# Placement of the staging buffer for the attention output's low half in the transposed store path

A Trainium2 kernel in raw Bass, reviewed for correctness before it was run.

## The reference

~~~python
import jax, jax.numpy as jnp
from jax import lax
import numpy as np
D_MODEL = 1024
BATCH = 1
SEQ = 2048
DEPTH = 1
DEC_BATCH = 1
DEC_SEQ = 32
PAST_LEN = 1024
CHUNK = 64
MIX_WIDTH = D_MODEL
SB_WIDTH = MIX_WIDTH // 2
SB_HEAD_DIM = 64
SB_HEADS = SB_WIDTH // SB_HEAD_DIM
POOL_WIDTH = MIX_WIDTH - SB_WIDTH
POOL_WINDOWS = (2, 4, 8, 16)
POOL_GROUPS = len(POOL_WINDOWS)
POOL_GC = POOL_WIDTH // POOL_GROUPS
POOL_HIST = max(POOL_WINDOWS) - 1
IN_WIDTH = 3 * SB_WIDTH + POOL_WIDTH
D_FF = -(-8 * D_MODEL // (3 * 256)) * 256
Q_BLOCK = 128
ALPHA = (2 * DEPTH) ** 0.25
BETA = (8 * DEPTH) ** -0.25
LN_EPS = 1e-5
kernel_name = "stickbreak_pool_hybrid_stream_step"
def _layer_norm(x, g, b):
    xf = x.astype(jnp.float32)
    mu = jnp.mean(xf, axis=-1, keepdims=True)
    var = jnp.mean(jnp.square(xf - mu), axis=-1, keepdims=True)
    return ((xf - mu) * lax.rsqrt(var + LN_EPS) * g.astype(jnp.float32) + b.astype(jnp.float32)).astype(x.dtype)
def _sb_block(qb, qpos, k, v, kpos):
    z = jnp.einsum('bqhd,bkhd->bhqk', qb.astype(jnp.float32), k.astype(jnp.float32)) * (SB_HEAD_DIM ** -0.5)
    mask = kpos[None, :] < qpos[:, None]
    log_beta = jax.nn.log_sigmoid(z)
    log_1m = jnp.where(mask, log_beta - z, 0.0)
    after = lax.cumsum(log_1m, axis=3, reverse=True) - log_1m
    a = jnp.where(mask, jnp.exp(log_beta + after), 0.0)
    return jnp.einsum('bhqk,bkhd->bqhd', a, v.astype(jnp.float32))
def _stick_breaking(q, k, v, q_start):
    B, T, H, dh = q.shape
    qbs = min(Q_BLOCK, T)
    nblk = T // qbs
    qpos = q_start + jnp.arange(T, dtype=jnp.int32)
    kpos = jnp.arange(k.shape[1], dtype=jnp.int32)
    qs = q.reshape(B, nblk, qbs, H, dh).transpose(1, 0, 2, 3, 4)
    ps = qpos.reshape(nblk, qbs)
    out = lax.map(lambda a: _sb_block(a[0], a[1], k, v, kpos), (qs, ps))
    return out.transpose(1, 0, 2, 3, 4).reshape(B, T, H * dh)
def _pool_mix(u, hist, start_pos, pool_w, pool_scale):
    B, T, C = u.shape
    ue = jnp.concatenate([hist.astype(jnp.float32), u.astype(jnp.float32)], axis=1)
    csum = jnp.concatenate([jnp.zeros((B, 1, C), jnp.float32), jnp.cumsum(ue, axis=1)], axis=1)
    pos = start_pos + jnp.arange(T, dtype=jnp.int32)
    P = POOL_HIST
    diffs = []
    for g, w in enumerate(POOL_WINDOWS):
        lo_c, hi_c = g * POOL_GC, (g + 1) * POOL_GC
        hi = csum[:, P + 1:P + 1 + T, lo_c:hi_c]
        lo = csum[:, P + 1 - w:P + 1 - w + T, lo_c:hi_c]
        cnt = jnp.minimum(w, pos + 1).astype(jnp.float32)[None, :, None]
        diffs.append((hi - lo) / cnt - ue[:, P:, lo_c:hi_c])
    d = jnp.stack(diffs, axis=2)
    y = jnp.einsum('btgc,gcd->btgd', d, pool_w.astype(jnp.float32)).reshape(B, T, C)
    y = y * pool_scale.astype(jnp.float32)
    return y.astype(u.dtype), ue[:, -P:].astype(u.dtype)
def _layer(x, k_hist, v_hist, pool_hist, start_pos, w_in, pool_w, pool_scale, w_out,
           ln1_g, ln1_b, w_gate, w_up, w_down, ln2_g, ln2_b):
    B, T, _ = x.shape
    h = x @ w_in
    q = h[..., :SB_WIDTH].reshape(B, T, SB_HEADS, SB_HEAD_DIM)
    k = h[..., SB_WIDTH:2 * SB_WIDTH].reshape(B, T, SB_HEADS, SB_HEAD_DIM)
    v = h[..., 2 * SB_WIDTH:3 * SB_WIDTH].reshape(B, T, SB_HEADS, SB_HEAD_DIM)
    u = h[..., 3 * SB_WIDTH:]
    k_all = jnp.concatenate([k_hist.astype(k.dtype), k], axis=1)
    v_all = jnp.concatenate([v_hist.astype(v.dtype), v], axis=1)
    a_out = _stick_breaking(q, k_all, v_all, start_pos).astype(x.dtype)
    p_out, new_pool = _pool_mix(u, pool_hist, start_pos, pool_w, pool_scale)
    mix = jnp.concatenate([a_out, p_out], axis=-1) @ w_out
    x1 = _layer_norm(ALPHA * x + mix, ln1_g, ln1_b)
    ffn = (jax.nn.silu(x1 @ w_gate) * (x1 @ w_up)) @ w_down
    y = _layer_norm(ALPHA * x1 + ffn, ln2_g, ln2_b)
    return y, k, v, new_pool
def setup_inputs(seed: int = 0) -> dict:
    key = jax.random.key(seed)
    ks = jax.random.split(key, 16)
    f32 = jnp.float32
    nrm = lambda k_, s: jax.random.normal(k_, s, f32)
    col_scale = jnp.concatenate([jnp.ones((2 * SB_WIDTH,), f32), jnp.full((SB_WIDTH,), BETA, f32),
                                 jnp.ones((POOL_WIDTH,), f32)])
    return {
        "x_prompt": nrm(ks[0], (BATCH, SEQ, D_MODEL)),
        "x_sample": nrm(ks[1], (DEC_BATCH, DEC_SEQ, D_MODEL)),
        "cache_k": nrm(ks[2], (DEC_BATCH, PAST_LEN, SB_HEADS, SB_HEAD_DIM)),
        "cache_v": nrm(ks[3], (DEC_BATCH, PAST_LEN, SB_HEADS, SB_HEAD_DIM)) * BETA,
        "state_pool": nrm(ks[4], (DEC_BATCH, POOL_HIST, POOL_WIDTH)),
        "w_in": nrm(ks[5], (D_MODEL, IN_WIDTH)) * (D_MODEL ** -0.5) * col_scale[None, :],
        "pool_w": nrm(ks[6], (POOL_GROUPS, POOL_GC, POOL_GC)) * (POOL_GC ** -0.5),
        "pool_scale": 1.0 + 0.02 * nrm(ks[7], (POOL_WIDTH,)),
        "w_out": nrm(ks[8], (MIX_WIDTH, D_MODEL)) * (MIX_WIDTH ** -0.5) * BETA,
        "ln1_g": 1.0 + 0.02 * nrm(ks[9], (D_MODEL,)),
        "ln1_b": 0.02 * nrm(ks[10], (D_MODEL,)),
        "w_gate": nrm(ks[11], (D_MODEL, D_FF)) * (D_MODEL ** -0.5),
        "w_up": nrm(ks[12], (D_MODEL, D_FF)) * (D_MODEL ** -0.5) * BETA,
        "w_down": nrm(ks[13], (D_FF, D_MODEL)) * (D_FF ** -0.5) * BETA,
        "ln2_g": 1.0 + 0.02 * nrm(ks[14], (D_MODEL,)),
        "ln2_b": 0.02 * nrm(ks[15], (D_MODEL,)),
    }
def reference(x_prompt, x_sample, cache_k, cache_v, state_pool, w_in, pool_w, pool_scale, w_out,
              ln1_g, ln1_b, w_gate, w_up, w_down, ln2_g, ln2_b):
    Bp = x_prompt.shape[0]
    yp = x_prompt
    ys = x_sample
    for _ in range(DEPTH):
        k_hist0 = jnp.zeros((Bp, 0, SB_HEADS, SB_HEAD_DIM), x_prompt.dtype)
        pool_hist0 = jnp.zeros((Bp, POOL_HIST, POOL_WIDTH), x_prompt.dtype)
        yp, k_p, v_p, pool_p = _layer(yp, k_hist0, k_hist0, pool_hist0, 0, w_in, pool_w, pool_scale, w_out,
                                      ln1_g, ln1_b, w_gate, w_up, w_down, ln2_g, ln2_b)
        ys, k_s, v_s, pool_s = _layer(ys, cache_k, cache_v, state_pool, cache_k.shape[1], w_in, pool_w,
                                      pool_scale, w_out, ln1_g, ln1_b, w_gate, w_up, w_down, ln2_g, ln2_b)
    return (yp, ys, k_p, v_p, pool_p, k_s, v_s, pool_s)
_drawn_inputs = setup_inputs
def setup_inputs(seed=0):
    import zlib
    import numpy as np
    out = dict(_drawn_inputs(seed))
    spreads = {}
    factors = {'cache_k': 20.968,
     'pool_scale': 22.05,
     'ln1_g': 2.813,
     'ln1_b': 2.873,
     'ln2_g': 8.238,
     'ln2_b': 8.231,
     'cache_v': 4.312}
    for name, (base, spread) in spreads.items():
        noise = np.random.default_rng([zlib.crc32(name.encode()), seed]).standard_normal(out[name].shape)
        drawn = base * np.exp(spread * noise) if base else spread * noise
        out[name] = __import__('jax').numpy.asarray(drawn.astype(out[name].dtype))
    for name, factor in factors.items():
        out[name] = (out[name] * factor).astype(out[name].dtype)
    return out
~~~

## The kernel before

This version failed with a data race:

~~~text
RaceCondition: Single-core race (core 0)
WRITE(o_part_89) without proper synchronization with prior op READ(o_hi_86) that updates o_stored0 to 16, but this WRITE only waited on o_stored0 >= 0. The prior op is SDMA packets on HWDGE queue of SP (qSPDynamicHW) engines 0,1,2,3,4,5,6,7,8,9,10,11,12,13,14,15 (#171 on engine 0).
Prior Instruction I-383 :  SP DMACopy wait:S[o_lo]>=1 out=[dt.float32@mixT_scratch_set:[[2080, 64], [1, 512]]] in=[dt.float32@o_hi_86_set:[[512, 64], [1, 512]]] queue=qSPDynamicHW mode=Copy oob_is_err=True cce_op=AluOpType.bypass single_packet=False ant_dge_precooked=False  update:S[o_stored0]+=16
Current Instruction I-19464 : ACT Activation wait:S[o_sum]>=1 out=[dt.float32@o_part_89_set:[[512, 64], [1, 512]]] in=[dt.float32@bank7_set+32768:[[512, 64], [1, 512]], 0, 1, 0] func=ActivationFunctionType.Copy  update:S[o_low]++1
~~~

Parts that the change does not touch are left out, as marked.

~~~python
import itertools
from collections import namedtuple
from contextlib import ExitStack, contextmanager
import concourse.bass as bass
from concourse import mybir
F32 = mybir.dt.float32
F32R = mybir.dt.float32r
ALU = mybir.AluOpType
ACT = mybir.ActivationFunctionType
P = 128
D = 1024
KD = D // P
SEQ = 2048
DEC = 32
TOK = SEQ + DEC
PT = SEQ // P
PAST = 1024
CT = PAST // P
SBW = 512
HEADS = 8
HD = 64
HC = SBW // P
WINDOWS = (2, 4, 8, 16)
HIST = 15
FF = 2816
FC = FF // P
ALPHA = 2.0 ** 0.25
EPS = 1e-5
NEG = -(2.0 ** 100)
BLOCKS = 4
BT = 4
BW = BT * P
Item = namedtuple("Item", "block head chunk tile width first last sample macro size group")
def list_items():
    items, group = [], 0
    for b in range(BLOCKS):
        for h in range(HEADS):
            for c in range(b, -1, -1):
                m = len(items)
                items += [Item(b, h, c, t, (t + 1) * P if c == b else BW, c == b, c == 0, False, m, BT, group)
                          for t in range(BT)]
            group += 1
        if b == SAMPLE_BLOCK:
            for h in range(0, HEADS, 4):
                for c in (2, 1, 0):
                    items.append(Item(b, h, c, 0, BW if c < 2 else P, c == 2, c == 0, True, len(items), 1, group))
                group += 1
    return items
SAMPLE_BLOCK = 1
ITEMS = list_items()
N = len(ITEMS)
BASE = [next(n for n in range(N) if ITEMS[n].block == b) for b in range(BLOCKS)] + [N]
def r32(ap):
    return ap.bitcast(F32)
def build(nc, x_prompt, x_sample, xT_prompt, xT_sample, cache_kT, cache_v, state_poolT, w_in, pool_w, pool_scaleT,
          w_out, ln1_g, ln1_b, w_gate, w_up, w_down, ln2_g, ln2_b,
          y_prompt, y_sample, kp_out, vp_out, pp_out, ks_out, vs_out, ps_out):
    xp = x_prompt.rearrange("a t d -> (a t) d")
    xs = x_sample.rearrange("a t d -> (a t) d")
    cv = cache_v.rearrange("a t h d -> (a t) (h d)")
    yp = y_prompt.rearrange("a t d -> (a t) d")
    ys = y_sample.rearrange("a t d -> (a t) d")
    qT_d = nc.dram_tensor("qT_scratch", [2, SBW, TOK], F32R).ap()
    kT_d = nc.dram_tensor("kT_scratch", [2, SBW, TOK], F32R).ap()
    kcT_d = nc.dram_tensor("kcT_scratch", [2, SBW, PAST], F32R).ap()
    mixT_d = nc.dram_tensor("mixT_scratch", [2, D, TOK], F32R).ap()
    vp_d = nc.dram_tensor("v_scratch", [HEADS, PT, P, 2 * HD], F32R).ap()
    vs_d = nc.dram_tensor("v_sample_scratch", [HEADS, DEC, 2 * HD], F32R).ap()
    vc_d = nc.dram_tensor("v_cache_scratch", [HEADS, CT, P, 2 * HD], F32R).ap()
    top = ExitStack()
    used = []
    def sem(n):
        used.append(nc.alloc_semaphore(name=n))
        return used[-1]
    @contextmanager
    def phase():
        with ExitStack() as ctx:
            yield ctx
            numbers = sorted(x.num for x in used)
            starts = [x for x in numbers if x - 1 not in numbers]
            ends = [x + 1 for x in numbers if x + 1 not in numbers]
            with nc.Block() as block:
                @block.sync
                def _(sp):
                    for lo, hi in zip(starts, ends):
                        sp.sem_clear(range(lo, hi))
            for x in used:
                nc.release_semaphore(x)
            used.clear()
    def sb(ctx, n, shape, dt=F32):
        return ctx.enter_context(nc.sbuf_tensor(n, shape, dt))
    with top:
        passed = nc.alloc_semaphore(name="passed")
        bank = [top.enter_context(nc.psum_tensor(f"bank{i}", [P, 512], F32)) for i in range(8)]
        ident = sb(top, "ident", [P, P])
        ident_r = sb(top, "ident_r", [P, P], F32R)
        mask = sb(top, "mask", [P, P])
        mask_r = sb(top, "mask_r", [P, P], F32R)
        maskd_r = sb(top, "maskd_r", [P, P], F32R)
        eps_t = sb(top, "eps_t", [P, 1])
        with phase() as ctx:
            stream(nc, ctx, sem, sb, passed, bank, ident, ident_r, mask, mask_r, maskd_r, eps_t, qT_d, kT_d, kcT_d,
                   vp_d, vs_d, vc_d, mixT_d, xp, xs, xT_prompt, xT_sample, cache_kT, cv, state_poolT, w_in, pool_w,
                   pool_scaleT, w_out, ln1_g, ln1_b, w_gate, w_up, w_down, ln2_g, ln2_b, yp, ys, kp_out, vp_out, ks_out, vs_out, pp_out, ps_out)
def stream(nc, ctx, sem, sb, passed, bank, ident, ident_r, mask, mask_r, maskd_r, eps_t, qT_d, kT_d, kcT_d, vp_d, vs_d, vc_d,
           mixT_d, xp, xs, xT, xT_s, ckT, cv, state, w_in, pool_w, pool_scale, w_out, ln1_g, ln1_b, w_gate, w_up, w_down,
           ln2_g, ln2_b, yp, ys, kp_out, vp_out, ks_out, vs_out, pp_out, ps_out):
    XW = BW + DEC
    SAMPLE_ROWS, SAMPLE_COLS = slice(P - 2 * DEC, P - DEC), slice(XW + DEC - P, XW + DEC)
    LOW_ROWS, LOW_COLS = slice(P - DEC, P), slice(XW, XW + DEC)
    RB, RL, RK, RV = 9, 5, 6, 3
    AT_BETA, AT_LEFT, AT_A, AT_TURN, AT_HI, AT_V = 1, 1, 2, 6, 7, 8
    DRAIN = AT_V + 4
    QW = 256
    PAIRS = FC // 2
    ROOM = 67744
    x1T = [sb(ctx, f"x1T{j}", [P, KD, XW], F32R) for j in range(2)]
    acc = [sb(ctx, f"acc{u}", [P, BT, D]) for u in range(2)]
    acc_s = sb(ctx, "acc_s", [P, D])
    acc_s_from = nc.sbuf_base - 4 * D
    s_part, s_nat = sb(ctx, "s_part", [P, HD]), sb(ctx, "s_nat", [P, P])
    gain, bias = sb(ctx, "gain", [P, D]), sb(ctx, "bias", [P, D])
    stats, mv = sb(ctx, "stats", [P, BT + 1, 2, 6]), sb(ctx, "mv", [P, BT + 1, 2])
    lnv, rstd = sb(ctx, "lnv", [P, BT + 1]), sb(ctx, "rstd", [P, BT + 1])
    zero_t = sb(ctx, "zero_t", [P, 1])
    def twice(n, dims):
        lo = sb(ctx, n, [P, *dims], F32R)
        size = 4
        for x in dims:
            size *= x
        assert size % 32 == 0
        return lo, nc.alloc_sbuf_tensor_at(n + "_raw", [P, *dims], F32, offset=nc.sbuf_base - size)
    gw = [[sb(ctx, f"gw_hi{u}", [P, KD, P], F32R), *twice(f"gw_lo{u}", (KD, P))] for u in range(4)]
    gw3_from = nc.sbuf_base - 8 * KD * P
    dw_from = nc.sbuf_base
    dw = [[sb(ctx, f"dw_hi{u}", [P, D], F32R), *twice(f"dw_lo{u}", (D,))] for u in range(2)]
    hT = [[sb(ctx, f"hT_hi{u}", [P, XW + DEC], F32R), *twice(f"hT_lo{u}", (XW,))] for u in range(2)]
    sb(ctx, "room", [P, ROOM // 4])
    room_end = nc.sbuf_base
    at = [0]
    def piece(n, dims, dt=F32R, rows=P):
        size = 4
        for x in dims:
            size *= x
        size = -(-size // 32) * 32
        at[0] += size
        assert at[0] <= ROOM
        return nc.alloc_sbuf_tensor_at(n, [rows, *dims], dt, offset=room_end - ROOM + at[0] - size)
    def again(n, dims, dt, rows=P):
        size = 4
        for d in dims:
            size *= d
        return nc.alloc_sbuf_tensor_at(n, [rows, *dims], dt, offset=room_end - ROOM + at[0] - size)
    k_st = [piece(f"k_st{u}", (BW,)) for u in range(RK)]
    v_st = [piece(f"v_st{u}", (BT, P)) for u in range(RV)]
    q_st = [piece(f"q_st{u}", (2, BW)) for u in range(2)]
    beta = [piece(f"beta{u}", (BW,), F32) for u in range(RB)]
    left = [piece(f"left{u}", (BW + 8,), F32) for u in range(RL)]
    aT = [[piece(f"aT{u}{j}", (BW,)) for j in range(2)] for u in range(2)]
    o_hi, o_lo = piece("o_hi", (BW,)), piece("o_lo", (BW,))
    o_t = again("o_t", (BW,), F32)
    o_part = nc.alloc_sbuf_tensor_at("o_part", [HD, BW], F32, offset=room_end - ROOM + at[0] - 8 * BW)
    def rows_for(g):
        return slice(0, HD) if g % 2 == 0 else slice(HD, P)
    at[0] = 0
    mixT = [piece(f"mixT{j}", (KD, w)) for j, w in enumerate((XW + DEC, BW))]
    wo = []
    for u in range(2):
        hi, lo = piece(f"wo_hi{u}", (KD, QW)), piece(f"wo_lo{u}", (KD, QW))
        wo.append([hi, lo, again(f"wo_raw{u}", (KD, QW), F32)])
    low = nc.alloc_sbuf_tensor_at("low_rows", [P, D], F32, offset=room_end - ROOM)
    class Places:
        def __init__(self, start, size):
            self.at, self.end = start, start + size
        def tile(self, n, dims, dt=F32R, rows=P):
            size = 4
            for x in dims:
                size *= x
            t = nc.alloc_sbuf_tensor_at(n, [rows, *dims], dt, offset=self.at)
            self.at += -(-size // 32) * 32
            assert self.at <= self.end, n
            return t
    KEY, POOLED, VALUE, QUERY = "kuvq"
    SEEN = HIST + 1
    S0 = SEEN + BW + SEEN
    first_room = Places(room_end - ROOM, ROOM)
    weights_room = Places(dw_from, 25088)
    slot3_room, acc_s_room = Places(gw3_from, 8 * KD * P), Places(acc_s_from, 4 * D)
    def staging(b, main, d_room, col_room):
        w, wide = (XW, S0 + DEC) if b == 0 else (BW, SEEN + BW)
        n = "first" if b == 0 else "later"
        return (main.tile(f"{n}_colu", (wide,), F32), [main.tile(f"{n}_lad{k}", (wide,), F32) for k in range(2)],
                [[main.tile(f"{n}_qk{u}{j}", (w,)) for j in range(2)] for u in range(2)],
                {KEY: main.tile(f"{n}_colk", (w,), F32), VALUE: col_room.tile(f"{n}_colv", (w,), F32)},
                main.tile(f"{n}_vparts", (BT, 2, 2, HD)),
                [d_room.tile(f"{n}_d{j}", (wide - SEEN,)) for j in range(2)])
    kin = slot3_room.tile("kin", (SBW,), F32)
    vin = nc.alloc_sbuf_tensor_at("vin", [P, SBW], F32, offset=gw3_from)
    kparts = slot3_room.tile("kparts", (2, SBW))
    vparts_c = nc.alloc_sbuf_tensor_at("vparts_c", [P, HEADS, 2, HD], F32R, offset=gw3_from + 4 * SBW)
    colu, lad, qk, col, vparts, d_parts = ([x, y, y, y] for x, y in zip(
        staging(0, first_room, first_room, first_room), staging(1, weights_room, acc_s_room, slot3_room)))
    vparts_s = first_room.tile("vparts_s", (2, 2, HD), F32R, DEC)
    pw_raw = first_room.tile("pw_raw", (4, P), F32)
    hist, rcount = first_room.tile("hist", (4, SEEN), F32), first_room.tile("rcount", (SEEN,), F32)
    pw = [weights_room.tile(f"pw{j}", (4, P)) for j in range(2)]
    pscale, halo = weights_room.tile("pscale", (4,), F32), weights_room.tile("halo", (4, SEEN), F32)
    W_COLUMN = {QUERY: 0, KEY: 4, VALUE: 8, POOLED: 12}
    CHUNKS = [(kind, c) for c in range(4) for kind in (POOLED, KEY, VALUE)] + [(QUERY, c) for c in range(4)]
    PS = 64
    NP = BLOCKS * len(CHUNKS)
    def place(n):
        return (n // 16, *CHUNKS[n % 16])
    def done_slot(n):
        m = n % 16
        return PS * (n // 16) + (6 + 2 * m if m < 2 else 62 + 2 * (m - 14) if m >= 14 else 4 * m + 4)
    done_at = {done_slot(n): n for n in range(NP)}
    split_at = {done_slot(n) + (2 if n % 16 == 14 else 3): n + 3 for n in range(NP - 3)}
    def by_vector(n):
        return n < 3 or n % 16 == 1
    def split_count(n):
        return sum(by_vector(x) == by_vector(n) for x in range(n + 1))
    def parts_of(b, m):
        if b == 0:
            return [(0, BW // 2), (BW // 2, BW // 2 + DEC)]
        return [(0, BW // 2), (BW // 2, BW // 2)] if m < 2 or m >= 14 else [(0, BW)]
    def work_of(b, s):
        if s < 8 or s >= PS - 8:
            e, part = (s % 8) // 2 % 2, (s % 8) // 4
            return (0 if s < 8 else 14) + e, part, range(4 * (s % 2), 4 * (s % 2) + 4)
        m, i = divmod(s, 4)
        if len(parts_of(b, m)) == 2:
            return m, i // 2, range(4 * (i % 2), 4 * (i % 2) + 4)
        return m, 0, range(2 * i, 2 * i + 2)
    def p_bank(b, n, cols):
        if b == 0:
            return bank[(GU_BANK if cols.start == 0 else Z_BANK) + n % 2][:, 0:cols.stop - cols.start]
        return bank[GU_BANK + n % 2][:, cols]
    def evictions(b, n):
        if b == 0:
            return [(p_bank(0, n, slice(at0, at0 + w)), slice(at0, at0 + w)) for at0, w in parts_of(0, 2)]
        return [(p_bank(b, n, slice(0, BW)), slice(0, BW))]
    def colu_cols(cols):
        if cols.stop <= BW:
            return [(slice(0, cols.stop - cols.start), slice(SEEN + cols.start, SEEN + cols.stop))]
        return [(slice(0, BW - cols.start), slice(SEEN + cols.start, SEEN + BW)),
                (slice(BW - cols.start, XW - cols.start), slice(S0, S0 + DEC))]
    def pair_of(n):
        b, kind, c = place(n)
        return 0 if kind == POOLED else 1 if kind == KEY else 1 - c % 2
    use_of, stored_before = {}, [[0], [0]]
    for n in range(NP):
        if place(n)[1] != VALUE:
            u = pair_of(n)
            use_of[n] = len(stored_before[u]) - 1
            stored_before[u].append(stored_before[u][-1] + (64 if n < 16 else 32))
    pair_order = {n: i for i, n in enumerate(n for n in range(NP) if place(n)[1] in (KEY, QUERY))}
    def order_pair(n):
        return pair_order[n]
    KC_AT = [(b, s) for b in (1, 2, 3) for s in (20, 32, 44)][1:]
    def order_of(n, kind):
        b, k, c = place(n)
        assert k == kind
        return 4 * b + c
    def col_stored_before(i):
        return 16 * i + 16 * min(i, 4)
    def v_stored_before(i):
        return 32 * i + 16 * min(i, 4)
    XP = 4 * BLOCKS + 1
    def x_before(b):
        return 4 * b + (b > 0)
    PIECES_OF = [[(0, 0), (0, 1), None, (1, 0), (1, 1)]] + [[(0, 0), (0, 1), (1, 0), (1, 1)]] * (BLOCKS - 1)
    def x_raw(b, x):
        if PIECES_OF[b][x] is None:
            return acc_s[:, 0:KD * DEC].rearrange("p (k n) -> p k n", k=KD)
        h, q = PIECES_OF[b][x]
        return acc[b % 2][:, 2 * h + q, :].rearrange("p (k n) -> p k n", k=KD // 2)
    def x_part(b, x):
        if PIECES_OF[b][x] is None:
            return slice(None), slice(0, KD), slice(BW, XW)
        h, q = PIECES_OF[b][x]
        return slice(None), slice(q * KD // 2, (q + 1) * KD // 2), slice(h * BW // 2, (h + 1) * BW // 2)
    w_loaded = [sem(f"w_loaded{u}") for u in range(3)]
    x_in, x_free = [sem(f"x_in{x}") for x in range(BT + 1)], sem("x_free")
    w_hi, w_lo, first_w_lo, p_done = sem("w_hi"), sem("w_lo"), sem("first_w_lo"), sem("p_done")
    p_evicted = [sem(f"p_evicted{u}") for u in range(2)]
    p_hi, p_vhi, p_vlo = sem("p_hi"), sem("p_vhi"), sem("p_vlo")
    v_turned = sem("v_turned")
    u_link, d_made, d_hi_done, d_lo_done = (sem(f"u_{n}") for n in ("link", "d", "d_hi", "d_lo"))
    pooled, pooled_hi, pooled_lo = sem("pooled"), sem("pooled_hi"), sem("pooled_lo")
    halo_zeroed, ladder_link, ladder_done = sem("halo_zeroed"), sem("ladder_link"), sem("ladder_done")
    pre_loaded = [sem(f"pre_loaded{k}") for k in range(3)]
    parts_stored = [sem(f"parts_stored{u}") for u in range(2)]
    col_stored = {kind: sem(f"col_stored_{kind}") for kind in (KEY, VALUE)}
    v_stored, tails_stored = sem("v_stored"), sem("tails_stored")
    kc_loaded, kc_hi, kc_lo, kc_stored = (sem(f"kc_{n}") for n in ("loaded", "hi", "lo", "stored"))
    vc_loaded, vc_hi, vc_lo, vc_stored = (sem(f"vc_{n}") for n in ("loaded", "hi", "lo", "stored"))
    k_loaded, v_loaded = ([sem(f"{n}_loaded{u}") for u in range(r)] for n, r in (("k", RK), ("v", RV)))
    q_loaded = [sem(f"q_loaded{u}") for u in range(2)]
    q_zeroed, z_parts, av_parts = sem("q_zeroed"), sem("z_parts"), sem("av_parts")
    z_done, beta_done, rest_done, left_done, carry_done, a_done, turn_done, aT_hi, aT_lo, av_done = (
        sem(f"a_{n}") for n in ("z", "beta", "rest", "left", "carry", "a", "turn", "aT_hi", "aT_lo", "av"))
    o_low, o_sum, o_hi_done, o_lo_done = (sem(f"o_{n}") for n in ("low", "sum", "hi", "lo"))
    o_stored = [sem(f"o_stored{u}") for u in range(2)]
    s_turned = sem("s_turned")
    mixT_loaded, x_loaded, par_loaded = sem("mixT_loaded"), sem("x_loaded"), sem("par_loaded")
    wo_loaded = [sem(f"wo_loaded{u}") for u in range(2)]
    wo_hi, wo_lo, m_sums, m_added = (sem(n) for n in ("wo_hi", "wo_lo", "m_sums", "m_added"))
    bn, var, lnd, rs, centred, normed, shifted = (
        sem(f"n_{n}") for n in ("bn", "var", "ln", "rs", "centred", "normed", "shifted"))
    x_turned, x_hi, x_lo = (sem(f"x_{n}") for n in ("turned", "hi", "lo"))
    g_loaded = [sem(f"g_loaded{u}") for u in range(4)]
    d_loaded = [sem(f"d_loaded{u}") for u in range(2)]
    g_hi, g_lo, u_lo, d_hi, d_lo = (sem(n) for n in ("g_hi", "g_lo", "u_lo", "d_hi", "d_lo"))
    gate_up, sig, silu, prod, h_hi, h_lo, down, summed = (
        sem(f"f_{n}") for n in ("gate_up", "sig", "silu", "prod", "h_hi", "h_lo", "down", "sum"))
    y_stored, filled = sem("y_stored"), sem("filled")
    last_up, last_prod, last_hi, last_lo = (sem(f"last_{n}") for n in ("up", "prod", "hi", "lo"))
    folded = sem("folded")
    blank, made, cast = sem("c_blank"), sem("c_made"), sem("c_cast")
    gain_moved, end_normed, end_shifted = sem("end_gain"), sem("end_normed"), sem("end_shifted")
    GU_BANK, D_BANK, Z_BANK, T_BANK, O_BANK = 0, 2, 4, 6, 7
    z_ring = {b: [4, 5] for b in range(BLOCKS)}
    t_ring = {b: [6] for b in range(BLOCKS)}
    z_at, z_prev, t_at, t_prev = [], [], [], []
    z_user, t_user = {}, {}
    for n, it in enumerate(ITEMS):
        k = n - BASE[it.block]
        for ring, places, prevs, users in ((z_ring[it.block], z_at, z_prev, z_user),
                                           (t_ring[it.block], t_at, t_prev, t_user)):
            places.append(ring[k % len(ring)])
            prevs.append(users.get(places[-1]))
            users[places[-1]] = n
    Load = namedtuple("Load", "slot freed_by parts_before issues done item head parts")
    k_loads, v_loads, q_loads = [], [], []
    k_of, v_of, q_of = {}, {}, {}
    sample_items = [n for n in range(N) if ITEMS[n].sample]
    def key_tiles(n):
        return ITEMS[n].width // P if ITEMS[n].sample else 1
    def add_load(loads, ring, n, head, last_user, issues, part=0, of=1):
        j = len(loads)
        old = loads[j - ring] if j >= ring else None
        parts = sum(of - 1 if loads is k_loads else key_tiles(m) - 1 for m in sample_items if m < n) + part + 1 \
            if part < of - 1 else None
        loads.append(Load(j % ring, old and old.item, old and old.parts, issues,
                          (old.done if old else 0) + 16 * issues, last_user, head, parts))
        return j
    for n, it in enumerate(ITEMS):
        if n == it.macro:
            heads = range(it.head, it.head + 4) if it.sample else (it.head,)
            k_of[n] = [add_load(k_loads, RK, n, h, n + it.size - 1, 2, h - it.head, len(heads)) for h in heads]
            v_of[n] = [add_load(v_loads, RV, n, it.head, n + it.size - 1, 1, x, key_tiles(n)) for x in range(key_tiles(n))]
            if it.first:
                last = max(m for m in range(N) if ITEMS[m].group == it.group)
                q_of[it.group] = add_load(q_loads, 2, n, it.head, last, 4)
    macro_of_k = {j: n for n, js in k_of.items() for j in js}
    macro_of_v = {j: n for n, js in v_of.items() for j in js}
    macro_of_q = {j: next(n for n in range(N) if ITEMS[n].group == g) for g, j in q_of.items()}
    group_last = {it.group: n for n, it in enumerate(ITEMS)}
    sample_groups = [g for g in sorted(group_last) if ITEMS[group_last[g]].sample]
    def columns(u):
        it = ITEMS[u]
# ... lines 363 to 365 left out
    def own_heads(ap):
        return bass.AP(ap.tensor, ap.offset, [ap.ap[0], [P + DEC, 4], [1, DEC]])
    def after_sample(u):
        g = ITEMS[u].group
# ... lines 370 to 377 left out
    SEGMENTS = [(BASE[b], BASE[b + 1]) for b in range(BLOCKS)]
    A_STEPS = [hi - lo + DRAIN for lo, hi in SEGMENTS]
# ... lines 380 to 389 left out
    LEAD, PIECES = 13, 10
    MIX_SUM, MIX_ADD = LEAD + 3, LEAD + 4
# ... lines 392 to 397 left out
    M_STEPS = [norm_step(b) + tiles_of(b) + 1 for b in range(BLOCKS)]
    LN = [(1, 0), (1, 1), (2, 0), (1, 2), (2, 1), (1, 3), (2, 2), (2, 3)]
# ... lines 400 to 402 left out
    SLOTS = 264
    FP = PS * BLOCKS
    ATTENTION, MIX = range(2)
    SAMPLE_AT = BASE[SAMPLE_BLOCK + 1] - 6 - BASE[SAMPLE_BLOCK]
    FIRST_HEADS = 4
# ... lines 408 to 415 left out
    A_FROM = [72, 188, 456, 721]
    M_FROM = [128, 372, 637, 956]
    M_END = [188, 456, 721, 1022]
    NORM_FROM, NORM_EVERY = [196, 460, 725, 1022], [8, 6, 6, 3]
# ... lines 420 to 431 left out
    STATS_AT = [(0, 1, 2), (0, 2, 3), (0, 3, 2), (1, 0, 1)]
    CENTRE_AT = [(1, 1, 2), (1, 2, 3), (1, 3, 2), (2, 0, 1)]
    NORM_AT = [(2, 0, 3), (2, 1, 3), (2, 2, 2), (2, 3, 2)]
    SHIFT_AT = [(3, 0, 2), (3, 1, 0), (3, 2, 0), (4, 0, 2)]
    STORE_PAIR = 4
    with nc.Block() as block:
        @block.sync
        def _(sp):
            def load_k(j):
# ... lines 441 to 446 left out
                if it.sample:
                    sp.wait_ge(kc_stored, 32 * CT)
                rows = slice(ld.head * HD, ld.head * HD + HD)
                for half in range(2):
                    s = slice(half * HD, half * HD + HD)
                    if not it.sample:
                        src = kT_d[half, rows, it.chunk * BW:(it.chunk + 1) * BW]
# ... lines 454 to 477 left out
            def load_q(j):
# ... lines 479 to 484 left out
                for x, half in ((0, 0), (0, 1), (1, 0), (1, 1)):
                    s, j = slice(half * HD, half * HD + HD), half ^ x
                    if not it.sample:
                        sp.dma_start(r32(slot[s, x, :]), r32(qT_d[j, ld.head * HD:ld.head * HD + HD,
                                                                  it.block * BW:(it.block + 1) * BW]))\
                          .then_inc(q_loaded[ld.slot], 16)
                    else:
                        row = ld.head * HD
                        sp.dma_start(own_heads(r32(slot[s, x, 0:DEC])), r32(qT_d[j, row:row + 4 * HD, SEQ:TOK]).rearrange("(h d) t -> d h t", h=4))\
                          .then_inc(q_loaded[ld.slot], 16)
            def store_o(g):
                it = ITEMS[group_last[g]]
                sp.wait_ge(o_lo_done, g + 1)
                for j, part in enumerate((o_hi, o_lo)):
                    if it.sample:
                        dst = mixT_d[j, it.head * HD:(it.head + 4) * HD, SEQ:TOK].rearrange("(h d) t -> d h t", h=4)
                        src = part[rows_for(g), 0:4 * DEC].rearrange("d (h t) -> d h t", h=4)
                    else:
                        dst = mixT_d[j, it.head * HD:(it.head + 1) * HD, it.block * BW:(it.block + 1) * BW]
                        src = part[rows_for(g), :]
                    sp.dma_start(r32(dst), r32(src)).then_inc(o_stored[g % 2], 16)
# ... lines 506 to 511 left out
            AHEAD = 6
# ... lines 513 to 715 left out
            for b in range(BLOCKS):
                for s in range(PS):
                    S = PS * b + s
# ... lines 719 to 783 left out
        def _(pe):
# ... lines 785 to 967 left out
            def gate(b, p, e, g, i):
                pair = PAIRS * b + p
                L = 4 * pair + 2 * e + g
# ... lines 971 to 1030 left out
            for b in range(BLOCKS):
                for s in range(PS):
                    S = PS * b + s
# ... lines 1034 to 1072 left out
        def _(act):
            def attention(g, s):
                lo, hi = SEGMENTS[g]
                u = lo + s - AT_V - 1
                if lo <= u < hi and closes_group(u) and ITEMS[u].sample:
# ... lines 1078 to 1080 left out
                    for h in range(4):
                        own = slice(DEC * h, DEC * h + DEC)
                        m = act.activation(s_part[own, :], bank[O_BANK][own, h * P + HD:(h + 1) * P], ACT.Copy)
                    m.then_inc(o_low, 1)
                elif lo <= u < hi and closes_group(u):
                    og = ITEMS[u].group
                    act.wait_ge(av_done, u + 1)
                    act.wait_ge(o_sum, og)
                    act.activation(o_part[:, :], bank[O_BANK][HD:P, :], ACT.Copy).then_inc(o_low, 1)
                u = lo + s - AT_HI
                if lo <= u < hi:
# ... lines 1092 to 1181 left out
            def hidden_hi(b, p, e):
# ... lines 1183 to 1185 left out
                act.activation(hT[e][0][:, 0:w], hT[e][2][:, 0:w], ACT.Copy).then_inc(h_hi, 1)
            def turned_hi(done, at, t):
                act.wait_ge(x_turned, done - XP + 1)
                cols = cols_of(t) if t < BT else slice(BW, XW)
                for q in range(2):
                    src = bank[at + q][:, :].rearrange("p (k n) -> p k n", k=4)
                    m = act.activation(x1T[0][:, 4 * q:4 * q + 4, cols], src[:, :, rows_of(t)], ACT.Copy)
                m.then_inc(x_hi, 1)
# ... lines 1194 to 1222 left out
            def evict(n):
# ... lines 1224 to 1228 left out
                elif kind == QUERY:
                    pair_hi(n, HD ** -0.5).then_inc(p_hi, 1)
                elif kind == VALUE:
                    whole(n).then_inc(p_evicted[n % 2], 1)
# ... lines 1233 to 1288 left out
            for b in range(BLOCKS):
                for s in range(PS):
                    S = PS * b + s
# ... lines 1292 to 1393 left out
        def _(dve):
            def attention(g, s):
                lo, hi = SEGMENTS[g]
                u = lo + s - AT_V - 1
                if lo <= u < hi and closes_group(u) and ITEMS[u].sample:
# ... lines 1399 to 1401 left out
                    for h in range(4):
                        own = slice(DEC * h, DEC * h + DEC)
                        m = dve.tensor_tensor(s_nat[own, rows_for(og)], bank[O_BANK][own, h * P:h * P + HD], s_part[own, :], ALU.add)
                    m.then_inc(o_sum, 1)
                elif lo <= u < hi and closes_group(u):
# ... lines 1407 to 1410 left out
                    dve.wait_ge(o_low, og + 1)
                    dve.tensor_tensor(o_t[rows, :], bank[O_BANK][0:HD, :], o_part[:, :], ALU.add).then_inc(o_sum, 1)
                u = lo + s - AT_HI
                if lo <= u < hi:
# ... lines 1415 to 1555 left out
            def pair_lo(n):
# ... lines 1557 to 1559 left out
                for src, cols in evictions(b, n):
# ... lines 1561 to 1563 left out
                    else:
                        m = dve.scalar_tensor_tensor(lo, src, HD ** -0.5, r32(hi), ALU.mult, ALU.subtract)
                m.then_inc(p_evicted[n % 2], 1)
            def values_lo(n):
# ... lines 1568 to 1613 left out
            def pieces_lo(b, x):
                dve.wait_ge(x_hi, x_before(b) + x + 1)
                to = x_part(b, x)
                dve.tensor_tensor(x1T[1][to], x_raw(b, x), r32(x1T[0][to]), ALU.subtract).then_inc(x_lo, 1)
            def turned_lo(done, at, t):
                dve.wait_ge(x_hi, done + 1)
                cols = cols_of(t) if t < BT else slice(BW, XW)
                for q in range(2):
                    src = bank[at + q][:, :].rearrange("p (k n) -> p k n", k=4)
                    to = (slice(None), slice(4 * q, 4 * q + 4), cols)
                    m = dve.tensor_tensor(x1T[1][to], src[:, :, rows_of(t)], r32(x1T[0][to]), ALU.subtract)
# ... lines 1625 to 1637 left out
            for b in range(BLOCKS):
                for s in range(PS):
                    S = PS * b + s
# ... lines 1641 to 1771 left out
        def _(pool):
# ... lines 1773 to 1881 left out
            for b in range(BLOCKS):
                for s in range(PS):
                    S = PS * b + s
# ... lines 1885 to 1924 left out
_OUTS = [(1, SEQ, D), (1, DEC, D), (SBW, SEQ), (SBW, SEQ), (SBW, HIST), (SBW, DEC), (SBW, DEC), (SBW, HIST)]
# ... lines 1926 to 1942 left out
def kernel(**inputs):
# ... lines 1944 to 1949 left out
    for name, laid in _laid_out(**{k: _np.asarray(v) for k, v in inputs.items()}).items():
        a = _np.ascontiguousarray(laid)
        arrays[f"in_{name}_dram"] = a
        args.append(nc.dram_tensor(f"in_{name}_dram", a.shape, _mybir.dt.from_np(a.dtype), kind="ExternalInput").ap())
    for i, shape in enumerate(_OUTS):
        args.append(nc.dram_tensor(f"out_{i}_dram", shape, _mybir.dt.float32, kind="ExternalOutput").ap())
# ... lines 1956 to 1960 left out
    def by_head(a):
        return by_token(a).reshape(1, -1, HEADS, HD)
    return y, ys, by_head(k), by_head(v), by_token(pool), by_head(ks), by_head(vs), by_token(pools)
~~~

## The change

Attention accumulates each head group in PSUM bank 7, on the normal path with one half of the value product on partitions 0–63 and the other on 64–127. ScalarE copies the upper half down into `o_part`, VectorE adds it to the lower half, and the sum is split into `o_hi` and `o_lo` for storing. The change gives `o_part` its own SBUF tensor instead of laying it over `o_hi`. The copy for one group can then run while the previous group's `o_hi` is still being stored.

~~~diff
--- before.py
+++ after.py
@@ -117,8 +117,9 @@
     x1T = [sb(ctx, f"x1T{j}", [P, KD, XW], F32R) for j in range(2)]
     acc = [sb(ctx, f"acc{u}", [P, BT, D]) for u in range(2)]
     acc_s = sb(ctx, "acc_s", [P, D])
     acc_s_from = nc.sbuf_base - 4 * D
+    o_part = sb(ctx, "o_part", [HD, BW])
     s_part, s_nat = sb(ctx, "s_part", [P, HD]), sb(ctx, "s_nat", [P, P])
     gain, bias = sb(ctx, "gain", [P, D]), sb(ctx, "bias", [P, D])
     stats, mv = sb(ctx, "stats", [P, BT + 1, 2, 6]), sb(ctx, "mv", [P, BT + 1, 2])
     lnv, rstd = sb(ctx, "lnv", [P, BT + 1]), sb(ctx, "rstd", [P, BT + 1])
@@ -158,9 +159,8 @@
     left = [piece(f"left{u}", (BW + 8,), F32) for u in range(RL)]
     aT = [[piece(f"aT{u}{j}", (BW,)) for j in range(2)] for u in range(2)]
     o_hi, o_lo = piece("o_hi", (BW,)), piece("o_lo", (BW,))
     o_t = again("o_t", (BW,), F32)
-    o_part = nc.alloc_sbuf_tensor_at("o_part", [HD, BW], F32, offset=room_end - ROOM + at[0] - 8 * BW)
     def rows_for(g):
         return slice(0, HD) if g % 2 == 0 else slice(HD, P)
     at[0] = 0
     mixT = [piece(f"mixT{j}", (KD, w)) for j, w in enumerate((XW + DEC, BW))]
~~~

## The check

The check is the build for the chip, then a run in the instruction-level simulator with its race detector on. The run must end, and the outputs must be finite and agree with the reference within bounds. The ways it can end:

A. it passes
B. a data race: two accesses to the same memory (SBUF, PSUM or DRAM) that nothing orders, a PSUM bank conflict among them
C. a semaphore race: a wait that different increments can meet, or an increment or clear that is not ordered with a wait and can change what the wait sees
D. deadlock or hang: instructions wait on each other for ever, whether the build finds the cycle, the simulator stops, or the run times out
E. NaN or inf turns up in an output or on the way
F. wrong values: finite, but they differ from the reference by more than the check allows
G. a read of memory that was never written or still holds another tile's data, or an access out of bounds
H. the build refuses the kernel: no space, an operand or instruction that the hardware rules do not allow, or a check of the builder such as low-precision accumulation
I. the chip stops the program with an error

## The review, before the run

**The reported race.** The old `o_part` sat at `at[0] - 8 * BW`, which is exactly `o_hi`, always on partitions 0–63. ScalarE's copy for group g+1 waits only for `av_done` and `act.wait_ge(o_sum, og)`. Neither covers the store of an even group's `o_hi[0:64]`. With a private `o_part`, that conflict is gone.

**Order on the new buffer.**
- The one visible writer is ScalarE's `act.activation(o_part[:, :], bank[O_BANK][HD:P, :], ACT.Copy).then_inc(o_low, 1)`.
- The one visible reader is VectorE's `tensor_tensor`, behind `dve.wait_ge(o_low, og + 1)`. Each group is therefore written before it is read, the first included.
- Write after read: `o_sum` rises once per group, in group order, on both the normal and the sample path. Waiting for `og` means group og−1 has been summed.
- Groups run 0–7, 8–15, sample 16–17, 18–25 and 26–33. Sample groups use `s_part`, yet still count in `o_low` and `o_sum`, so group 18's wait for 18 is correct.

**Space.** Per partition, in bytes:
- constants about 2,592; `x1T` 34,816; `acc` 32,768; `acc_s` 4,096
- `s_part` and `s_nat` 768; `gain` and `bias` 8,192; small statistics about 416
- `gw` 32,768; `dw` 16,384; `hT` 8,960; `room` 67,744

That is about 209,504, and `o_part` adds 2,048, giving about 211,552. The Trainium skill's SBUF page gives 224 KiB less 16 KiB of descriptor scratch, or about 208 KiB. About 1.2 KB remains, so it fits, though not by much.

**Address arithmetic.**
- `acc_s_from = nc.sbuf_base - 4 * D` is taken before the new allocation, so it still names `acc_s`.
- `acc_s_room` holds two `d` tiles of 2,048 bytes, exactly 4,096, and does not reach `o_part`.
- `gw3_from`, `dw_from`, `twice` and `room_end` all read `nc.sbuf_base` later and shift together.
- The attention pieces sum to 67,744, exactly `ROOM`. `o_t = again(...)` still names `o_lo`, because `again` does not advance `at[0]`.
- The mix-phase tensors use 67,584 bytes of `room`. They no longer touch `o_part`, so that overlap has gone too.

**Other output buffers.** `o_t` shares bytes with `o_lo` on `rows_for(g)`, so consecutive groups use different partition halves. Reuse two groups later needs `o_stored[g % 2]` to reach 32·(g // 2), since `store_o` adds 16 twice per group. That wait must be in the elided lines before `dve.wait_ge(o_low, og + 1)`. The four missing lines have room for it, but it cannot be read. If it is there, ScalarE's `o_hi` write inherits it through `o_sum`.

**PSUM.** ScalarE reads quadrants 2–3 of bank 7 and VectorE reads quadrants 0–1. The read on VectorE also follows `o_low`, so they cannot collide. Reuse of the bank by TensorE depends on an elided wait. Group 1's products were already complete when the earlier run stopped, so that order has held once.

**Operands.** The shape `[HD, BW]`, dtype and start partition 0 are unchanged. VectorE has one PSUM and one SBUF input. No instruction or count changes, so the change adds no deadlock and no numerical difference.

**Least trusted.** The earlier run stopped at group 1, so everything later is unproven by it. The sample path is the most doubtful: `s_nat` is `[P, P]`, but group 16 fills only columns 0–63. If the elided transpose reads all 128 columns, the rest may need a fill that is not visible. Accumulation of four query tiles in bank 7 over several key chunks is also first exercised in block 1, and its start flags are elided.

Chances: A 0.68, B 0.11, C 0.02, D 0.04, E 0.02, F 0.06, G 0.03, H 0.03, I 0.01.

Forecast: A.

## The result

The version passed the check. It also gave the right result on a Trainium2 chip.

## Why

**The earlier run decides the cause.** Its two instructions are the SP store of group 0's `o_hi` (the output starts at offset 0 of `mixT_scratch`) and ScalarE's copy into `o_part`, which waits `S[o_sum]>=1` and is therefore group 1's.

The old offset was `room_end - ROOM + at[0] - 8 * BW`. At that point `at[0]` was 67,744, so `o_part` began at 63,648 inside `room`, exactly where `o_hi` begins.

`rows_for(g)` moves `o_hi` between partitions 0–63 and 64–127, but `o_part` always lies on 0–63. An odd group's copy could therefore overwrite the preceding even group's `o_hi` during its store. `act.wait_ge(o_sum, og)` shows only that the earlier sum was made. The store comes later, after `sp.wait_ge(o_lo_done, g + 1)`.

**The change removes the shared bytes.** No wait, count or instruction differs. Tensors allocated after `o_part`, except the two `d` tiles placed over `acc_s`, move by 2,048 bytes together, so their overlaps with one another stay the same. The pass shows that this placement was the whole reported fault.

**The private buffer is ordered both ways.**
- Write before read: ScalarE's copy ends in `.then_inc(o_low, 1)`, and VectorE waits `dve.wait_ge(o_low, og + 1)`.
- Read before the next write: VectorE's sum ends in `.then_inc(o_sum, 1)`, and the next copy waits `act.wait_ge(o_sum, og)`.
- The sample branches raise `o_low` and `o_sum` once per group too, so the two counts stay level with `og` through groups 16 and 17.

With only one buffer, something must hold ScalarE's next copy behind VectorE's read, and the `o_sum` wait does so directly. Whether the order on bank 7, in lines left out above, would also do so through `av_done` cannot be read, and a variant without the wait was not run.

**Where the line stands matters.** `acc_s_from = nc.sbuf_base - 4 * D` is evaluated before `o_part` is allocated. With the two lines swapped, `acc_s_from` would point 2,048 bytes into `acc_s`. The two 2,048-byte `d` tiles in `acc_s_room` would then cover the second half of `acc_s` and all of `o_part`. That puts pooling data for blocks 1–3 in the bytes of an attention buffer (not run).

**Space.** The allocations come to about 211,552 bytes per partition against about 212,800, and the build accepted them. The attention pieces already fill `ROOM` exactly. Another `piece` of 2,048 bytes would bring `at[0]` to 69,792 and trip `assert at[0] <= ROOM` (not run).

The old `o_part` also lay inside `wo_lo1` and `wo_raw1` of the mix phase, which span 59,392 to 67,584 of `room`. That overlap is gone too. No run reported a race there.

**Numbers.** Shape, dtype, start partition and arithmetic are the same. Only the address differs.

**Not settled.** The reuse of `o_hi`, `o_lo` and `o_t` two groups later needs a wait on `o_stored`, and reuse of bank 7 needs a wait by TensorE. Those lines are left out above. The pass shows that the order held, but not which line gives it. Whether an extra ScalarE wait on the store would also have cured the race was not run.

## On a chip

The simulator pass left open whether the chip would run the same instructions to the end with the same numbers; the chip run reported above gave the right result. The Trainium skill's VectorE page describes a hang for instructions whose two SBUF inputs start in different quadrants, and the sum that reads `o_part` has one PSUM and one SBUF input, so that rule does not reach it. This rests on the reported result, that page and the printed line; nothing shown says how many times the chip run was repeated.

## The review in hindsight

The forecast was right. The deciding step was to place the old `o_part` at "exactly `o_hi`, always on partitions 0–63" and then to follow `o_low` and `o_sum` over both the normal and the sample path. That showed the new buffer complete without any added wait.

The second useful step was the byte count, together with the remark that `acc_s_from` "is taken before the new allocation". An allocation inserted beside relative addresses can fail exactly there.

The review gave B a chance of 0.11 and listed four doubts: the `o_stored` wait, the bank 7 reuse, the columns of `s_nat` and the start flags of the accumulation over several key chunks. All four rest on lines left out above, and it marked them as such. The pass closed them in effect without showing the lines.

One argument was left unused. The change adds no wait and keeps every other overlap, so any race outside `o_part` would have had to be in the earlier version already. The earlier run stopped at the race it reported, so this argument limits what the change could add and does not clear the rest.

## What to carry to other kernels

When a buffer is laid over another one, compare partitions as well as byte offsets, and check that the writer waits for every reader of the other buffer, a store DMA included, not merely for its own consumer. When the cure is a private allocation, add up the bytes per partition. Then check every address computed from the running allocation pointer, since a tensor inserted between an allocation and the line that works back to it shifts what that line names.
